# A change to a kernel

A Trainium2 kernel in raw Bass. Each change is traced through the code before it is run; then its result is given, and at the end why.

## The inputs

From the reference program:

~~~python
D_MODEL = 1024
BATCH = 1
SEQ = 256
DEPTH = 2
FOX_HEADS = 4
FOX_HEAD_DIM = 64
MOBA_HEADS = 4
MOBA_HEAD_DIM = 64
MOBA_BLOCK = 256
MOBA_TOPK = 3
MOBA_Q_CHUNK = 32
MLA_HEADS = 8
MLA_NOPE_DIM = 64
MLA_ROPE_DIM = 32
MLA_V_DIM = 64
MLA_Q_RANK = 256
MLA_KV_RANK = 128
ROPE_THETA = 10000.0
T5_BUCKETS = 32
T5_MAX_DISTANCE = 128
Q_BLOCK = 128
D_FF = -(-8 * D_MODEL // (3 * 256)) * 256
RMS_EPS = 1e-6
FOX_W = FOX_HEADS * FOX_HEAD_DIM
MOBA_W = MOBA_HEADS * MOBA_HEAD_DIM
MLA_W = MLA_HEADS * MLA_V_DIM
MIX_WIDTH = FOX_W + MOBA_W + MLA_W
IN_SIZES = (FOX_W, FOX_W, FOX_W, FOX_HEADS, MOBA_W, MOBA_W, MOBA_W, MLA_Q_RANK, MLA_KV_RANK, MLA_ROPE_DIM)
IN_WIDTH = 3 * FOX_W + FOX_HEADS + 3 * MOBA_W + MLA_Q_RANK + MLA_KV_RANK + MLA_ROPE_DIM
DEPTH_2 = 4
CHUNK = 64
N_MIXERS = 3
NORM_EPS = 1e-6
N_SUBLAYER_NORMS = 6
HG_EXPAND = 128
HG_HEADS = D_MODEL // HG_EXPAND
HG_F_DIM = HG_HEADS * HG_EXPAND
HG_V_DIM = D_MODEL // HG_HEADS
HG_BLOCK = 16
HG_MID = HG_BLOCK // 2
def setup_inputs(seed=0):
    out = dict(first_inputs(seed))
    for name, value in second_inputs(seed + 1).items():
        if name != "x":
            out[name + "_2"] = value
    return out
def setup_inputs(seed=0):
    import zlib
    import numpy as np
    out = dict(_drawn_inputs(seed))
    spreads = {}
    factors = {}
    for name, (base, spread) in spreads.items():
        noise = np.random.default_rng([zlib.crc32(name.encode()), seed]).standard_normal(out[name].shape)
        drawn = base * np.exp(spread * noise) if base else spread * noise
        out[name] = __import__('jax').numpy.asarray(drawn.astype(out[name].dtype))
    for name, factor in factors.items():
        out[name] = (out[name] * factor).astype(out[name].dtype)
    return out
~~~

## The kernel

This version passes the check below. Parts that the changes do not touch are left out, as marked.

~~~python
from contextlib import ExitStack, contextmanager
import numpy as np
import concourse.bass as bass
from concourse import mybir
F32 = mybir.dt.float32
F32R = mybir.dt.float32r
U32 = mybir.dt.uint32
ALU = mybir.AluOpType
ACT = mybir.ActivationFunctionType
AXX = mybir.AxisListType.X
P = 128
S = 256
NT = S // P
D = 1024
KD = D // P
# ... lines 16 to 27 left out
ROPE = 32
MLA_QK = HD + ROPE
MLA_H = 8
HB = 16
NHB = P // HB
ADA_W = 2 * D
# ... lines 34 to 56 left out
def constants():
# ... lines 58 to 66 left out
    half = ROPE // 2
    inv = (f(1.0) / (f(10000.0) ** (np.arange(half, dtype=f) / f(half)))).astype(f)
    ang = np.arange(S, dtype=f)[:, None] * inv[None]
    for n, fn in (("cos", np.cos), ("sin", np.sin)):
        c[n] = fn(ang).astype(f).reshape(NT, P, half).transpose(1, 0, 2).reshape(P, -1)
# ... lines 72 to 91 left out
class Steps:
# ... lines 93 to 108 left out
    def at(self, name, back=0):
        if name not in self.table:
            return 1
        sem, value, where = self.table[name]
        mine = {i: reg for i, reg, _ in self.loops}
        for i in where:
            if i not in mine:
                value += (self.trips[i] - 1) * self.per.get((i, sem.name), 0)
        if back:
            value -= back * self.per.get((self.loops[-1][0], sem.name), 0)
        for i in where:
            if i in mine:
                value = mine[i] * self.per.get((i, sem.name), 0) + value
        return value
    def units(self, value, which, ring=None):
        for i, reg, units in self.loops:
            value = reg * (16 * units[which] // ring if ring else units[which]) + value
# ... lines 126 to 132 left out
        before, r, n = dict(self.count), self.r, self.n
# ... lines 134 to 143 left out
def program(nc, A, out, table, per, trips):
    ctx = ExitStack()
    with ctx:
        def sb(name, shape, dt=F32):
            return ctx.enter_context(nc.sbuf_tensor(name, shape, dt))
# ... lines 149 to 160 left out
        ones = sb("ones", [P, P])
# ... lines 162 to 167 left out
        at = [0]
        def m(shape):
            n = int(np.prod(shape))
            v = M[:, at[0]:at[0] + n]
            at[0] += n
            assert at[0] <= M.shape[1], at[0]
            names = "abcd"[:len(shape)]
            if len(shape) == 1:
                return v
            return v.rearrange(f"p ({' '.join(names)}) -> p {' '.join(names)}", **dict(zip(names[1:], shape[1:])))
# ... lines 178 to 181 left out
        Bt = ctx.enter_context(nc.psum_tensor("B", [P, 4, 512], F32))
        B = [Bt[:, i, :] for i in range(4)]
# ... lines 184 to 210 left out
        vector_step, gpsimd_step = sem("vector_step"), sem("gpsimd_step")
# ... lines 212 to 221 left out
        early_summed, tables_loaded, forget_loaded = sem("early_summed"), sem("tables_loaded"), sem("forget_loaded")
# ... lines 223 to 232 left out
        acc = m([ADA_W])
# ... lines 234 to 258 left out
        at[0] = 0
        scan_mask = m([2 * S]); intra = m([4 * P]); cross = m([4 * P // 2]); tile_mask = m([4 * (NHB + 1)])
        hv, hg = m([NT, D]), m([NT, D])
        hq, hf, hk, hl = (m([2, S]) for _ in range(4))
        hb = hf
        osq, hd = (tmp[:, i * 512:i * 512 + 512].rearrange("p (a b) -> p a b", a=2) for i in range(2))
        hstat = m([16])
        q_r, k_r, q_i, k_s = ([m([2, S]) for _ in range(2)] for _ in range(4))
        e_b = m([2, S])
        ends, sums = m([4, NHB + 1]), m([4, NHB + 1])
        gaps, falls = m([4, NHB * NHB]), m([4, NHB * NHB])
        start_fall = m([2, NHB])
        q_x = [m([2, P]) for _ in range(2)]
        far_keys, far_queries, key_end = m([4, P]), m([4, P]), m([2, P])
        ksT, S0, atm = m([2, P]), m([2, P]), m([4, P])
        hgrn_row = m([S])
        ho = xn
        at[0] = 0
        dbias = m([DIFF_H, S])
        cdist = m([S])
        dq, dk = m([DIFF_H, S]), m([DIFF_H, S])
        dv = m([NT, D])
        dss, dp = m([4, S]), m([4, S])
        dt1, dw = m([2, S]), m([2, S])
        dpT = m([3, P])
        dstat = m([4, 32])
        o_hi = [a_both[0][:, 0:2]] + [h_hi[:, 2 * u:2 * u + 2] for u in range(1, 4)]
        o_lo = [a_both[1][:, 0:2]] + [h_lo[:, 2 * u:2 * u + 2] for u in range(1, 4)]
        lamrow = m([4, HD])
        lam2 = m([16])
        diff_row = m([S])
        do = xn
        at[0] = 0
        band = m([4, S + P])
        pu = m([4, NT, CH])
        def pooled_parts(g):
            if g == POOL_ORDER[0]:
                return a_both[0][:, 0:2], a_both[1][:, 0:2]
            return h_hi[:, 2 * g:2 * g + 2], h_lo[:, 2 * g:2 * g + 2]
        rows_c, ident_c = tmp[:, 0:P], tmp[:, P:P + 8]
# ... lines 299 to 306 stand in the diff
            return w[r0:r0 + k * P, :].rearrange("(k p) n -> p k n", p=P)
        hgrn_units = [(g * D + c * CH) for c in range(4) for g in ((1, 0, 2, 3) if c else (2, 3, 1, 0))]
        def gains(p):
            if p[0] in "MF":
                a, b = {"M": (C_MIXA, C_MIXB), "F": (C_FFNA, C_FFNB)}[p[0]]
                return (lambda k: col[:, a + k:a + k + 1]), (lambda k: col[:, b + k:b + k + 1])
            c = C_SUB + (3 * int(p[0]) + "amb".index(p[1])) * KD
            return (lambda k: col[:, c + k:c + k + 1]), None
        def hgrn_bank(t, g):
            return 2 * t if g else 4 + 2 * t
        names = [f"{i}{c}" for i in range(4) for c in "amb"]
        input_of = dict(zip(names, ["F1"] + names))
        next_of = {p: n for n, p in input_of.items()}
        following = dict(zip(["M0", "F0", "M1", "F1"] + names[:-1], ["F0", "M1", "F1"] + names))
        def paired(p):
            return p[0] == "F" or p[1] in "ab" or p in ("0m", "3m")
        def folded(p):
            return p is not None and p[0] not in "MF" and p[1] in "ab"
        def turned_bank(p, t, k):
            if part_of(p) == 2:
                b = ((0, 1) if p in ("0m", "2m", "3m") else (2, 3)) + (4 + 2 * t, 5 + 2 * t)
                return B[b[k // 2]][:, (k % 2) * P:(k % 2) * P + P]
            return B[4 + 2 * t + k // 4][:, (k % 4) * P:(k % 4) * P + P]
        def part_of(p):
            return 2 if unscaled(p) or modulated(p) else 4
        def modulated(p):
            return p in ("F0", "M1", "F1")
        def wide(p, tag):
            return folded(p) and tag in ("second", "loop")
        def unscaled(p):
            return folded(p) or p in UNSCALED_MIXERS
        inverse_row = xn[:, 0, 0:S]
        inverse_diagonal = xn[:, 1, 0:S]
        gate_scaled = xn[:, 0, 2 * S:4 * S]
        low_part = xn[:, 1, 2 * S:4 * S]
        GATE_BANKS, UP_BANKS = (3, 0), (1, 2)
        diff_values, diff_turned = (3, 7, 3, 3), (3, 7, 0, 1)
        def diff_scores(j, g):
            return B[(4 if j < 12 else 0) + g][:, 0:S]
# ... lines 346 to 349 left out
            for other, jobs in jobs_of(p).items():
                if other == place:
                    return before + i
                before += len(jobs)
        def chunks_of(p):
            return [f"c{c}" for c in range(2, NCH - 1)] if jobs_of(p) else ["loop"]
        def tiles_of(v, t):
            return v[:, t * P:t * P + (t + 1) * P]
        def group_banks(kind):
            return {"fox": (5,), "mla": (0, 1), "moba": (2,)}[kind]
        @block.sync
        def _(sp):
            st = steps(sp, output_stored)
            def load(src, k=KD):
                slot = st.r % RING
                sp.wait_ge(unit_split, st.units(st.r + 1, 0))
                st.apart()
                n = src.shape[-1]
                sp.dma_start(shape3(raw[slot][:, 0:k * n], k) if k > 1 else raw[slot][:, 0:n], src)\
                    .then_inc(unit_loaded[slot], 16)
                st.r += 1
                st.n += 1
            def pair_of_blocks(p, w, parts, which):
                for half in range(2):
                    src = wrows(w, half * D // 2, KD // 2).rearrange("p k (m n) -> p k m n", m=parts)
                    slot = st.r % RING
                    dst = raw[slot][:, 0:KD * CH].rearrange("p (k two n) -> p k two n", k=KD // 2, two=2)
                    sp.wait_ge(unit_split, st.units(st.r + 1, 0))
                    sp.dma_start(dst[:, :, 0], src[:, :, which, 0:CH]).then_inc(pair_loaded[half], st.step(f"{p}.pair{half}", pair_loaded[half], 16))
                    sp.dma_start(dst[:, :, 1], src[:, :, which + 1, 0:CH]).then_inc(unit_loaded[slot], 16)
                    st.r += 1
                    st.n += 1
            def pair_of_columns(w, c, n):
                for half in range(2):
                    load(wrows(w, half * D // 2, KD // 2)[:, :, c:c + n], KD // 2)
            def ada_unit(l, third, k):
                load(A["w_ada"][l][k * P:k * P + P, third * ADA_W:third * ADA_W + ADA_W], 1)
                st.n -= 1
            def scale_unit(i):
# ... lines 389 to 395 stand in the diff
                def jobs(place):
                    for n, (what, i) in enumerate(jobs_of(p).get(place, ()), job_number(p, place, 0) or 0):
                        slot = n % RING
                        if n >= RING:
                            sp.wait_ge(job_summed, n - RING + 1)
                        if n == 0 or p == "F1":
                            sp.wait_ge(vector_step, st.at(f"M{p[1]}.x1"))
                        if what in ("gate", "scale"):
                            layer, c = (int(p[1]), 2 * ADA_W + D) if what == "gate" else (1, 2 * ADA_W)
                            src = A["w_ada"][layer][2 * i * P:2 * i * P + 2 * P, c:c + D].rearrange("(k p) n -> p k n", p=P)
                            sp.dma_start(shape3(job_raw[slot], 2), src).then_inc(job_loaded[slot], 16)
                        else:
                            src = A["w_ada"][1][i * P:i * P + P, what * ADA_W:what * ADA_W + ADA_W]
                            sp.dma_start(job_raw[slot], src).then_inc(job_loaded[slot], 16)
                def gate(i):
                    load(wgu[:, bass.ds(i * CH, CH)].rearrange("(k p) n -> p k n", p=P))
                def up(i):
                    load(wgu[:, bass.ds(i * CH + FF, CH)].rearrange("(k p) n -> p k n", p=P))
                def down(i):
                    load(wdn[bass.ds(i * CH, CH), :].rearrange("(k p) n -> p k n", p=P), 2)
                pair_of_blocks(p, wgu, 2, 0)
                gate(1)
                up(1)
                down(0)
                if jobs_of(p):
                    for c in range(1, NCH - 1):
                        jobs(f"E{c}")
                        gate(c + 1)
                        jobs(f"A{c}")
                        up(c + 1)
                        down(c)
                    jobs(f"E{NCH - 1}")
                else:
                    with st.loop(p, NCH - 3, STEP_UNITS) as j:
                        gate(j + 2)
                        up(j + 2)
                        down(j + 1)
                    gate(NCH - 1)
                    up(NCH - 1)
# ... lines 435 to 439 left out
            def early_unit(k):
                i = k - EARLY_DIRECT
                sp.dma_start(early_raw[i], A["w_ada"][0][k * P:k * P + P, 0:ADA_W]).then_inc(early_loaded[i], 16)
# ... lines 443 to 446 left out
            for t in range(NT):
                sp.dma_start(x[:, t, :], A["x"][0, t * P:t * P + P, :]).then_inc(x_loaded, st.step("x.loaded", x_loaded, 16))
            for k in EARLY_SUMMED:
                early_unit(k)
            for l in range(LAYERS):
# ... lines 452 to 456 left out
                for e in MIX_LOADS[l]:
# ... lines 458 to 466 left out
                    if l == 0 and e == "v_f":
                        for dst, src in ((tri.rearrange("p a b -> p (a b)"), A["K_tri"]), (cs[:, 0].rearrange("p a b -> p (a b)"), A["K_cos"]),
                                         (cs[:, 1].rearrange("p a b -> p (a b)"), A["K_sin"]), (causal, A["K_causal"])):
                            sp.dma_start(dst, src).then_inc(tables_loaded, st.step("tables", tables_loaded, 16))
# ... lines 471 to 495 left out
            for t in range(NT):
                sp.wait_ge(vector_step, st.at(f"3b.x{t}"))
                sp.dma_start(out[0, t * P:t * P + P, :], x[:, t, :]).then_inc(output_stored, st.step(f"out{t}", output_stored, 16))
            sp.wait_ge(output_stored, st.at("out1"))
        @block.tensor
        def _(pe):
# ... lines 502 to 509 left out
            def unit(rounded=False, half=None):
                if half:
                    pe.wait_ge(scalar_step, st.at(f"{half}.lead.rounded"))
# ... lines 513 to 520 left out
            def stationary(o, name, ready=None, kt=KD, halfway=None):
                hi, lo = unit()
                for c in range(2):
                    if halfway and c:
                        halfway()
                    for k in range(kt):
                        if ready and c == 0 and k % 4 == 0:
                            pe.wait_ge(vector_step, st.at(f"{ready}.h{NT - 1}.{k // 4}"))
                        s = slice(k * CH + c * P, k * CH + c * P + P)
# ... lines 530 to 532 left out
            def stationary_wide(banks, name, halfway=None):
                hi, lo = unit()
                for c in range(2):
                    if halfway and c:
                        halfway()
                    for k in range(KD):
                        s = slice(k * CH + c * P, k * CH + c * P + P)
# ... lines 540 to 542 left out
            def rounded_first(o, name, halfway=None):
                split = st.units(st.r + 1 + RING, 0)
                hi, lo = unit(True)
                part = lambda k, c: slice(k * CH + c * P, k * CH + c * P + P)
# ... lines 547 to 557 left out
            def moving(os, name, n, lh, ll, kt, stride, halfway=None, by=lambda v: v):
                hi, lo = unit()
                for t in range(NT):
                    if halfway and t:
                        halfway()
                    for c, (o, w) in enumerate(os[t]):
                        for k in range(kt):
                            s = slice(k * stride + c * 512, k * stride + c * 512 + w)
# ... lines 566 to 573 left out
            def into_y_tile(t, hi, lo, lh, ll, first, last, follower=None, halfway=None):
                for k in range(2):
                    if halfway and k:
                        halfway()
                    for c in range(2):
                        if follower and k == 1:
                            turned_input(follower, 0, c)
                        s = slice(k * D + c * 512, k * D + c * 512 + 512)
# ... lines 582 to 603 left out
            def idle_products(n, bank):
                for _ in range(n):
                    pe.matmul(bank[:, 0:P], ident[:, :], ones[:, :], start=True, stop=True)
# ... lines 607 to 617 left out
            def first_pair_folded(p, banks, names):
                units = [unit(), unit(half=p)]
                rounded, split = st.units(st.n, 1), st.units(st.r + RING, 0)
                first, second = (by_tokens(w, half, banks) for half, w in enumerate(units))
# ... lines 622 to 627 left out
                pe.wait_ge(vector_step, st.at(f"{p}.lead.half"))
# ... lines 629 to 644 left out
            def first_pair(p, banks, names, n=2 * CH):
                if modulated(p):
# ... lines 647 to 649 left out
                    if p == "M1":
                        pe.wait_ge(job_summed, st.at("M1.acc_scale"))
                        sum_columns("M1.cols_scale", acc_scale, B[banks[1]])
                    else:
                        idle_products(6, spare)
# ... lines 655 to 660 left out
                    idle_products(5, spare)
# ... lines 662 to 665 left out
                else:
                    units = [unit(True)]
                    split = st.units(st.r + RING, 0)
                    pe.wait_ge(vector_step, st.at(f"{p}.lead.half"))
# ... lines 670 to 678 left out
            def next_columns(p):
                if p == "F0":
                    pe.wait_ge(vector_step, st.at("F0.post"))
                    pe.wait_ge(job_summed, st.at("M1.acc0"))
                    sum_columns("M1.cols0", acc_next, B[3])
                    return
                if p == "M0":
                    pe.wait_ge(st.sem_of("M0.acc1"), st.at("M0.acc1"))
                    sum_rows("M0.rows1", acc[:, 0:D], (0, 1))
                pe.wait_ge(vector_step, st.at(f"{p}.ob3"))
                sum_columns(f"{p}.cols1", acc[:, D:2 * D], B[3])
            def by_tokens(w, half, banks, n=2 * CH):
                hi, lo = w
                def work(t, ready, part=None, ks=range(KD // 2)):
                    out = B[banks[t]][:, 0:n]
                    for i in ks:
                        k = half * KD // 2 + i
                        if ready and k % part_of(ready) == 0:
                            pe.wait_ge(vector_step, st.at(f"{ready}.h{t}.{k // part_of(ready)}"))
                        s = slice(i * n, i * n + n)
# ... lines 699 to 708 left out
            def stationary_half(o, w, c, name=None):
                hi, lo = w
                for k in range(KD):
                    s = slice(k * CH + c * P, k * CH + c * P + P)
# ... lines 713 to 715 left out
            def moving_half(o, w, t, name=None):
                hi, lo = w
                for k in range(KD):
                    s = slice(k * CH, k * CH + CH)
# ... lines 720 to 780 left out
            def mixer1(l):
# ... lines 782 to 786 left out
                def at(e):
                    st.r = first + MIX_LOADS[l].index(e)
# ... lines 789 to 801 left out
                if l == 0:
                    idle_products(4, B[7])
# ... lines 804 to 823 left out
                def scores(j):
# ... lines 825 to 837 left out
                    for t in range(NT):
                        o, qs, w = tiles_of(B[j % 2], t), slice(t * P, t * P + P), (t + 1) * P
# ... lines 840 to 890 left out
                def dense(s):
# ... lines 892 to 914 left out
                    elif s == 11:
# ... lines 916 to 918 left out
                        if l:
                            pe.wait_ge(st.sem_of(f"{p}.acc1"), st.at(f"{p}.acc1"))
                            sum_rows(f"{p}.rows1", acc[:, 0:D], (6, 7))
# ... lines 922 to 925 left out
                for s in range(19):
# ... lines 927 to 929 left out
                    if s == 17 and l == 0:
                        pe.wait_ge(vector_step, st.at("M0.acc2"))
                        sum_columns("M0.cols2", tmp, B[7])
                    elif s == 17:
                        pe.wait_ge(vector_step, st.at(f"{p}.m14"))
                        idle_products(6, B[0])
# ... lines 936 to 961 left out
            def sum_columns(name, src, o, by=ones[:, :], which=None):
                for k in range(src.shape[1] // P) if which is None else which:
                    mm = pe.matmul(o[:, k:k + P], src[:, k * P:k * P + P], by, start=True, stop=True)
                mm.then_inc(tensor_step, st.step(name))
            def hgrn(p):
# ... lines 967 to 976 left out
                def near_scores(c):
# ... lines 978 to 983 left out
                    for h in range(2):
                        for t in range(NT):
                            ts = slice(t * P, t * P + P)
# ... lines 987 to 996 left out
                def far_scores(c):
# ... lines 998 to 1002 left out
                    for i in range(4):
                        h, t = divmod(i, NT)
                        half = slice(i * P // 2, i * P // 2 + P // 2)
                        late = q_i[c % 2][:, h, t * P:t * P + P].rearrange("p (b two j) -> p b two j", two=2, j=HB)[:, :, 1, :]
                        pe.matmul(B[bo][:, half].rearrange("p (b j) -> p b j", j=HB), k_s[c % 2][:, h, t * P:t * P + P], late,
# ... lines 1008 to 1083 left out
            def diff(p):
                units = {}
                def half(e, c):
# ... lines 1087 to 1094 left out
                def scores(j):
# ... lines 1096 to 1102 left out
                    for g in range(2):
                        part = slice(g * HD, g * HD + HD)
# ... lines 1105 to 1155 left out
                half("k0", 0)
                half("k0", 1)
# ... lines 1158 to 1160 left out
                for s in range(19):
                    for e in dense.get(s, ()):
                        half(e[0:2], "ab".index(e[2]))
# ... lines 1164 to 1175 left out
                    if s == 16:
                        pe.wait_ge(vector_step, st.at(f"{p}.m15"))
                        idle_products(7, B[0])
# ... lines 1179 to 1185 left out
            def pooling(p):
# ... lines 1187 to 1198 left out
                pe.wait_ge(scalar_step, st.at(f"{p}.p{second}.ev"))
                for g in (first, second, third):
                    banded(g)
                tokens(fourth)
                hi, lo = unit()
                for g in POOL_ORDER:
                    if g == second:
                        banded(fourth)
                    pe.wait_ge(vector_step, st.at(f"{p}.pt{g}"))
                    for c in range(2):
                        for k in range(2):
                            s = slice((2 * g + k) * CH + c * P, (2 * g + k) * CH + c * P + P)
                            parts = pooled_parts(g)
                            mm = mm3(B[g][:, c * S:c * S + S], hi[:, s], lo[:, s], tokens_of(parts[0][:, k]), tokens_of(parts[1][:, k]), k == 0, k == 1)
                    if g != POOL_ORDER[-1]:
                        mm.then_inc(tensor_step, st.step(f"{p}o.tr{g}"))
                g = POOL_ORDER[-1]
                mm.then_inc(unit_multiplied, st.step(f"{p}o.tr{g}", unit_multiplied))
                for n in (0, 2):
                    pair = POOL_ORDER[n:n + 2]
                    into_y_pair(p, [f"{p}.out{v}" for v in pair],
                                [(h_hi[:, 2 * v:2 * v + 2], h_lo[:, 2 * v:2 * v + 2]) for v in pair], n == 0, n == 2,
                                lambda t, i: None if t else pe.wait_ge(vector_step, st.at(f"{p}o.h{pair[i]}")))
            def bias_rows():
                pe.wait_ge(gpsimd_step, st.at("t5.lhs"))
                pe.wait_ge(t5_loaded, st.at("t5.loaded"))
                for h in range(4):
                    mm = pe.matmul(B[h][:, 0:T5_W], t5_lhs[0:33, h * P:h * P + P], bucket[0:33, :],
                                   start=True, stop=True)
                mm.then_inc(tensor_step, st.step("t5.rows"))
            def columns(name, n, b, src):
                pe.wait_ge(st.sem_of(f"{name}.loaded"), st.at(f"{name}.loaded"))
                st.apart()
                pe.transpose(B[b][:, 0:n], src[0:n, :], ident[0:n, 0:n]).then_inc(tensor_step, st.step(f"{name}.T"))
            pe.wait_ge(c_loaded, st.at("c.loaded"))
            pe.transpose(B[4][:, 0:8], rows_c[0:8, :], ident_c[0:8, 0:8]).then_inc(tensor_step, st.step("c.T"))
            pe.wait_ge(scalar_step, st.at("c.col"))
            pe.wait_ge(early_loaded[0], 16)
# ... lines 1237 to 1256 stand in the diff
                    columns("L1", 27, 2, rows)
                elif c == 2:
                    columns("V", 96, 3, rows_v)
                    pe.wait_ge(scalar_step, st.at("L1.col"))
                    columns("W", 43, 2, rows_w)
                elif c == 4:
                    pe.wait_ge(scalar_step, st.at("W.col"))
                    pe.wait_ge(job_summed, st.at("F0.acc2"))
                    sum_rows("F0.rows2", acc[:, D:2 * D], (2, 3))
            def gate_of_last(c):
                if c == 6:
                    pe.wait_ge(job_summed, st.at("F1.acc2"))
                    sum_rows("F1.rows2", acc[:, D:2 * D], (2, 3))
            mixer1(0)
            ffn("F0", between_chunks)
            mixer1(1)
            ffn("F1", gate_of_last)
            pe.wait_ge(vector_step, st.at("F1.post"))
            for i in range(4):
                ffn(f"{i}a")
                (hgrn, diff, pooling)[i % 3](f"{i}m")
                ffn(f"{i}b")
        @block.scalar
        def _(act):
            st = steps(act, scalar_step)
            def hi(n):
                act.wait_ge(unit_loaded[st.r % RING], st.units(16 * (st.r // RING + 1), 0, RING))
                act.wait_ge(unit_multiplied, st.units(st.n + 1, 1))
                act.activation(w_hi[st.n % RING][:, 0:n], raw[st.r % RING][:, 0:n], ACT.Copy).then_inc(unit_rounded, 1)
                st.r += 1
                st.n += 1
            def hi_lead(p, n):
                if paired(following[p]):
                    act.wait_ge(pair_loaded[0], st.at(f"{following[p]}.pair0"))
                hi(n)
            def wait_pair(p):
                if paired(p):
                    act.wait_ge(pair_loaded[1], st.at(f"{p}.pair1"))
            def hi_half(p, n, half):
                if half == 0:
# ... lines 1297 to 1299 left out
                s = slice(half * n // 2, half * n // 2 + n // 2)
                i = act.activation(w_hi[st.n % RING][:, s], raw[st.r % RING][:, s], ACT.Copy)
                if half == 0:
# ... lines 1303 to 1309 left out
            def square(name, i, src):
                st.apart()
                act.drain()
                act.activation(junk[:, 0:src.shape[-1]], src, ACT.Square, accum_out=stat[:, 0, i:i + 1]).then_inc(scalar_step, st.step(name))
# ... lines 1314 to 1386 left out
            def ffn(p, lead, after=lambda c: None):
                def move_low(p, tag, which, banks):
                    for c in range(2):
                        mm = copy(low_part[:, c * S:c * S + S], B[banks[c]][:, S:2 * S])
                    mm.then_inc(scalar_step, st.step(f"{p}.{tag}.{which}_low"))
# ... lines 1392 to 1681 left out
            def diff(p):
# ... lines 1683 to 1691 left out
                def move_turned(j):
# ... lines 1693 to 1696 left out
                    s = slice(t * P, (2 * t + 1) * P)
# ... lines 1698 to 1749 left out
            def pooling(p):
                def first_values(u, which):
                    act.wait_ge(unit_multiplied, st.at(f"{p}.p{second}"))
                    for t, b in enumerate((first, second)):
                        mm = act.activation(pu[:, u, t], which(B[b]), ACT.Identity, scale=stat[:, 2, t:t + 1])
# ... lines 1755 to 1844 left out
        def _(dve):
# ... lines 1846 to 1851 left out
            def lo_first(p, n):
# ... lines 1853 to 1856 left out
                lo_part(0, n // 2).then_inc(vector_step, st.step(f"{p}.lead.half"))
# ... lines 1858 to 1883 left out
            def boundary(done, p, n=0, factor=1.0, lead=0):
                def post_norm(t):
# ... lines 1886 to 1889 left out
                    for c in range(2):
                        s = slice(c * 512, c * 512 + 512)
# ... lines 1892 to 1897 left out
                def post_norm_halves(t):
# ... lines 1899 to 1902 left out
                    for g in range(2):
                        s = slice(g * 512, g * 512 + 512)
# ... lines 1905 to 1908 left out
                    for g in range(2):
                        s = slice(g * 512, g * 512 + 512)
# ... lines 1911 to 1966 left out
            def ffn(p, lead, after=lambda c: None):
                def jobs(place):
                    for n, (what, i) in enumerate(jobs_of(p).get(place, ()), job_number(p, place, 0) or 0):
# ... lines 1970 to 1973 left out
                        if what in ("gate", "scale"):
                            o, tag = (acc[:, D:2 * D], f"{p}.even{i}") if what == "gate" else (acc_scale, f"M1.scale_even{i}")
# ... lines 1976 to 1984 left out
                        else:
                            o = acc if what else acc_next
                            if i == 0:
                                dve.wait_ge(bias_loaded, st.at("M1.bias1" if what else "M1.bias_scale"))
                            dve.scalar_tensor_tensor(o, v, col[:, C_C + i:C_C + i + 1], o, ALU.mult, ALU.add)\
                                .then_inc(job_summed, st.step(f"M1.acc{what}", job_summed))
                def join(tag, which, banks):
                    dve.wait_ge(scalar_step, st.at(f"{p}.{tag}.{which}_low"))
                    for c in range(2):
                        s = slice(c * S, c * S + S)
                        i = tt(gate_scaled[:, s], B[banks[c]][:, 0:S], low_part[:, s], ALU.add)
                    i.then_inc(vector_step, st.step(f"{p}.{tag}.{which}_joined"))
                    dve.wait_ge(vector_step, st.at(f"{p}.{tag}.{which}_joined"))
# ... lines 1998 to 2050 left out
                dve.wait_ge(unit_multiplied, st.at(f"{p}.last.up"))
                tt(halves(tmp[:, 2 * S:4 * S]), shuffled(tmp[:, 0:2 * S]), shuffled(B[1]), ALU.mult)\
                    .then_inc(vector_step, st.step(f"{p}.last.mul"))
                dve.wait_ge(scalar_step, st.at(f"{p}.last.ahi"))
                tt(last_rows[1], tmp[:, 2 * S:4 * S], last_rows[0].bitcast(F32), ALU.subtract)\
                    .then_inc(vector_step, st.step(f"{p}.last.act"))
                if lead:
                    lo(lead)
            def lead_out():
                for _ in range(3):
                    lo(2 * D)
            def rest_out():
                lo(2 * D)
                lo(LEAD)
            LEAD, MIX_LEAD = KD * CH, KD // 2 * LATENTS
            def mac(p, third, k, o):
                if k == 0:
                    dve.wait_ge(bias_loaded, st.at(f"{p}.bias{third}"))
                dve.wait_ge(unit_loaded[st.r % RING], st.units(16 * (st.r // RING + 1), 0, RING))
                dve.wait_ge(unit_split, st.units(st.r + RING, 0))
                dve.scalar_tensor_tensor(o, raw[st.r % RING][:, 0:ADA_W], col[:, C_C + k:C_C + k + 1], o,
                                                 ALU.mult, ALU.add).then_inc(unit_split, st.step(f"{p}.acc{third}", unit_split))
                st.r += 1
            def first_mac(k):
                dve.wait_ge(unit_loaded[st.r % RING], st.units(16 * (st.r // RING + 1), 0, RING))
                dve.wait_ge(unit_split, st.units(st.r + RING, 0))
                v, c = raw[st.r % RING][:, 0:ADA_W], col[:, C_C + k:C_C + k + 1]
                i = dve.scalar_tensor_tensor(acc, v, c, acc, ALU.mult, ALU.add) if k else ts(acc, v, c, None)
                i.then_inc(unit_split, st.step("M0.ring", unit_split))
                st.r += 1
            def early_mac(i):
                k = EARLY_SUMMED[i]
                dve.wait_ge(early_loaded[k - EARLY_DIRECT], 16)
                if i:
                    dve.wait_ge(early_summed, i)
                else:
                    dve.wait_ge(unit_split, st.at("M0.ring"))
                v, c = early_raw[k - EARLY_DIRECT], col[:, C_C + k:C_C + k + 1]
                if i < len(EARLY_SUMMED) - 1:
# ... lines 2090 to 2097 stand in the diff
                tt(col[:, C_PART:C_PART + KD], B[3][:, 0:KD], col[:, C_BIAS:C_BIAS + KD], ALU.add).then_inc(vector_step, st.step("M0.part.0"))
                dve.scalar_tensor_tensor(col[:, C_PART + KD:C_PART + 2 * KD], B[3][:, KD:2 * KD], 1.0,
                                         col[:, C_BIAS + KD:C_BIAS + 2 * KD], ALU.add, ALU.add).then_inc(vector_step, st.step("M0.part.1"))
            def first_half_modulation(g):
                dve.wait_ge(vector_step, st.at("M0.part.1"))
                dve.wait_ge(tensor_step, st.at(f"M0.cols0.{g}"))
                s = lambda c: slice(c + 4 * g, c + 4 * g + 4)
                tt(col[:, s(C_PART + KD)], B[2 - g][:, s(KD)], col[:, s(C_PART + KD)], ALU.add)
                tt(col[:, s(C_MIXB)], B[2 - g][:, s(0)], col[:, s(C_PART)], ALU.add)
                dve.drain()
                tt(col[:, s(C_MIXA)], col[:, s(C_PART + KD)], col[:, s(C_MIX)], ALU.mult).then_inc(vector_step, st.step(f"M0.ada0.{g}"))
            def first_modulation(l):
                dve.wait_ge(scalar_step, st.at(f"L{l}.col"))
                dve.wait_ge(tensor_step, st.at(f"M{l}.cols0"))
                ts(col[:, C_MIXB:C_MIXB + KD], B[3][:, 0:KD], 1.0, None)
                dve.scalar_tensor_tensor(col[:, C_MIXA:C_MIXA + KD], B[3][:, KD:2 * KD], 1.0, col[:, C_MIX:C_MIX + KD],
                                         ALU.add, ALU.mult).then_inc(vector_step, st.step(f"M{l}.ada0"))
            def ffn_scale(p, cols, o):
                dve.wait_ge(tensor_step, st.at(f"{p}.{cols}"))
                dve.scalar_tensor_tensor(col[:, C_FFNA:C_FFNA + KD], o[:, 0:KD], 1.0,
                                         col[:, C_FFN:C_FFN + KD], ALU.add, ALU.mult).then_inc(vector_step, st.step(f"{p}.ada2"))
            def next_columns(p):
                if p == "M1":
                    first_modulation(1)
                    return
                l = p[1]
                dve.wait_ge(tensor_step, st.at(f"M{l}.cols1"))
                ts(col[:, C_FFNB:C_FFNB + KD], B[3][:, 0:KD], 1.0, None).then_inc(vector_step, st.step(f"M{l}.ada1"))
            def gate_gain(p, g, rows, gains, banks):
                dve.wait_ge(tensor_step, st.at(rows))
                dve.wait_ge(st.sem_of(gains), st.at(gains))
                for c in range(2):
                    tt(g[:, c * 512:c * 512 + 512], g[:, c * 512:c * 512 + 512], B[banks[c]], ALU.mult)\
                        .then_inc(vector_step, st.step(f"{p}.post"))
            def mixer1(l):
                p = f"M{l}"
                first = st.r - 2
                def at(e):
                    st.r = first + MIX_LOADS[l].index(e)
# ... lines 2137 to 2139 left out
                def mac_of(i):
                    if l == 0:
                        at(f"m{i}")
                        mac(p, 1, i, acc)
# ... lines 2144 to 2301 left out
            def hgrn(p):
# ... lines 2303 to 2306 left out
                def forget(c):
# ... lines 2308 to 2312 left out
                    tt(halves_pair(hf), shuffled_pair(B[0]), halves_pair(spread(hgrn_row, slice(0, P))), ALU.mult).then_inc(vector_step, st.step(f"{p}.f{c}.ev"))
# ... lines 2314 to 2343 left out
                def products(c):
                    i = c % 2
                    dve.wait_ge(unit_multiplied, st.at(f"{p}.q{c}"))
                    tt(halves_pair(hq), shuffled_pair(B[1]), halves_pair(spread(hgrn_row, slice(0, P))), ALU.mult).then_inc(vector_step, st.step(f"{p}.q{c}.ev"))
# ... lines 2348 to 2364 left out
                def far(c):
# ... lines 2366 to 2368 left out
                    shape = lambda v: v.rearrange("p (b j) -> p b j", j=HB)
                    dve.copy_predicated(late, shape(cross.bitcast(U32)), shape(B[1 if c == 3 else 5][:, 0:2 * P])).then_inc(vector_step, st.step(f"{p}.level{c}"))
# ... lines 2371 to 2447 left out
            def diff(p):
# ... lines 2449 to 2456 left out
                def move_keys(u):
                    dve.wait_ge(unit_multiplied, st.at(f"{p}.k{u}"))
                    b = B[(0, 2, 2, 0)[u]]
                    tt(halves_pair(dk[:, 2 * u:2 * u + 2, :]), shuffled_pair(b), halves_pair(spread(diff_row, slice(0, P))), ALU.mult)\
# ... lines 2461 to 2610 left out
            for i in range(len(EARLY_SUMMED)):
# ... lines 2612 to 2655 left out
        def _(pool):
            st = steps(pool, gpsimd_step)
            def rms(name, after, i0, i1, n, i2=1):
                pool.wait_ge(scalar_step, st.at(after))
                st.apart()
                a = slice(i0, i1, i2)
# ... lines 2662 to 2674 left out
            def unshifted(p, t):
                for g in range(4):
                    unshifted_part(p, t, g)
            def unshifted_part(p, t, g):
                c = C_MIXB if p[0] == "M" else C_FFNB
                b = col[:, c:c + KD]
                n = part_of(p)
                pool.wait_ge(scalar_step, st.at(f"{p}.hh{t}.{g}"))
                pool.tensor_tensor(shape3(xn[:, t, n * g * P:n * g * P + n * P], n),
                                   h_hi[:, n * g:n * g + n, t, :].bitcast(F32),
                                   b[:, n * g:n * g + n].unsqueeze(2).to_broadcast([P, n, P]), ALU.subtract)\
                    .then_inc(gpsimd_step, st.step(f"{p}.unshifted{t}.{g}"))
            def boundary(post, p):
                for t in range(NT):
# ... lines 2689 to 2694 left out
                    if modulated(p):
                        for g in (2 * t, 2 * t + 1):
                            unshifted_part(p, 0, g)
# ... lines 2698 to 2720 left out
            def group_norm(p, kind):
                n, a, b = GROUPS[kind]
                both = slice(n, n + 4, 3)
# ... lines 2724 to 2731 left out
            def mixer1(l):
# ... lines 2733 to 2762 left out
                half = ROPE // 2
                for tag, v, heads in (("q", qlat, MLA_H), ("k", None, 1)):
                    if v is None:
                        x1 = lat[:, :, 384:384 + half]
                        x2 = lat[:, :, 384 + half:384 + ROPE]
                        o1, o2 = krot[:, :, 0:half], krot[:, :, half:ROPE]
                        c_, s_ = cs[:, 0], cs[:, 1]
                        r = [m_[:, 0:NT * half].rearrange("p (t d) -> p t d", t=NT) for m_ in rot]
                    else:
                        x1, x2 = v[:, :, :, HD:HD + half], v[:, :, :, HD + half:]
                        o1, o2 = x1, x2
                        c_, s_ = (cs[:, i].unsqueeze(2).to_broadcast([P, NT, heads, half]) for i in range(2))
# ... lines 2775 to 2788 left out
            def hgrn(p):
# ... lines 2790 to 2793 left out
                for c in range(4):
# ... lines 2795 to 2799 left out
                    def scaled(o, v, by):
                        return pool.tensor_tensor(o, v, by.unsqueeze(3).to_broadcast([P, o.shape[1], o.shape[2], HB]), ALU.mult)
# ... lines 2802 to 2836 left out
                    pool.dma_start(lamrow.rearrange("p a b -> p (a b)"), A["diff_lambda_2"].rearrange("a b c -> a (b c)").to_broadcast([P, 4 * HD]))\
                        .then_inc(vectors_loaded, st.step(f"{p}.const", vectors_loaded, 16))
                else:
                    pool.dma_start(band.rearrange("p a b -> p (a b)"), A["K_band"])\
                        .then_inc(vectors_loaded, st.step(f"{p}.const", vectors_loaded, 16))
            def layer_vectors(l, name):
                for v, r, k in (("g_mix_pre", 0, 8), ("g_ffn_pre", 8, 8), ("g_group", 16, 8), ("g_q_lat", 24, 2),
                                ("g_kv_lat", 26, 1)):
                    pool.dma_start(rows[r:r + k, :], vec(A[v], l))\
                        .then_inc(vectors_loaded, st.step(f"{name}.{v}", vectors_loaded, 16))
                st.alias(f"{name}.loaded", f"{name}.g_kv_lat")
            def forget_row(l):
                pool.dma_start(bforget, A["b_forget"][l:l + 1, :].to_broadcast([P, 4]))\
                    .then_inc(forget_loaded, st.step(f"L{l}.forget", forget_loaded, 16))
            pool.memset(half_power[:, :], -0.5)
            pool.memset(ones[:, :], 1.0).then_inc(gpsimd_step, st.step("half"))
            pool.dma_start(rows[27:43, :], A["b_ada"][0:1, 0:ADA_W].rearrange("a (k p) -> (a k) p", p=P))\
                .then_inc(vectors_loaded, st.step("L0.bias", vectors_loaded, 16))
            layer_vectors(0, "L0")
            pool.wait_ge(gpsimd_step, st.at("half"))
            pool.memset(t5_lhs[32:33, :], NEG).then_inc(gpsimd_step, st.step("t5.masked"))
            pool.wait_ge(t5_loaded, st.at("t5.loaded"))
            pool.wait_ge(gpsimd_step, st.at("t5.masked"))
            for h in range(4):
                d = pool.tensor_copy(t5_lhs[0:32, h * P:h * P + P], lat[0:32, 0, h:h + 1].to_broadcast([32, P]))
            d.then_inc(gpsimd_step, st.step("t5.lhs"))
            pool.wait_ge(gpsimd_step, st.at("t5.lhs"))
            def gain_row(name, g, l):
                v = A["g_mix_post" if name[0] == "M" else "g_ffn_post"]
                pool.dma_start(post[g][:, :], v[l:l + 1, :].to_broadcast([P, D]))\
                    .then_inc(post_gain_loaded[g], st.step(f"{name}.gain", post_gain_loaded[g], 16))
            boundary(None, "M0")
            pool.memset(logf, 0.0)
            pool.memset(qf, 0.0)
            pool.memset(kf, 0.0)
            pool.memset(km, 0.0).then_inc(gpsimd_step, st.step("zeros.all"))
            pool.wait_ge(gpsimd_step, st.at("zeros.all"))
            for v, even, odd in ((qf, 96, 32), (kf, HD, 0)):
                pool.memset(v[even:even + 1, 0:4:2, :], 1.0)
# ... lines 2876 to 2888 stand in the diff
            pool.wait_ge(t5_moved, st.at("t5.out"))
            pool.dma_start(t5_bias, skew[:, 0:P * T5_W].rearrange("h (p j) -> p h j", j=T5_W)[:, :, P - 1:P - 1 + S])\
                .then_inc(t5_returned, st.step("t5.bias", t5_returned, 16))
            gain_row("M0", 0, 0)
            gain_row("F0", 1, 0)
            mixer1(0)
            boundary("M0", "F0")
            pool.wait_ge(tensor_step, st.at("M0.cols1"))
            acc_bias(2, 0, acc)
            pool.wait_ge(vector_step, st.at("M0.x1"))
            gain_row("M1", 0, 1)
            acc_bias(0, 1, acc_next)
            scale_bias()
            layer_vectors(1, "L1")
            forget_row(1)
            pool.wait_ge(vector_step, st.at("F0.h1.3"))
            for i in range(4):
                for j in range(3):
                    pool.dma_start(rows_v[(3 * i + j) * 8:(3 * i + j) * 8 + 8, :],
                                   A["norm_gains_2"][i, 2 * j:2 * j + 1, :].rearrange("a (k p) -> (a k) p", p=P))\
                        .then_inc(gains_loaded, st.step("W.loaded", gains_loaded, 16))
            for v, r, k in (("hgrn_lb_raw_2", 0, 32), ("hgrn_gnorm_2", 32, 2), ("diff_subln_2", 34, 1),
                            ("pool_scale_2", 35, 8)):
                pool.dma_start(rows_w[r:r + k, :], A[v].rearrange("a (k p) -> (a k) p", p=P))\
                    .then_inc(gains_loaded, st.step("W.loaded", gains_loaded, 16))
            st.alias("V.loaded", "W.loaded")
            pool.wait_ge(tensor_step, st.at("F0.rows2"))
            acc_bias(1, 1, acc)
            boundary("F0", "M1")
            pool.wait_ge(vector_step, st.at("F0.x1"))
            gain_row("F1", 1, 1)
            mixer1(1)
            boundary("M1", "F1")
            pool.wait_ge(tensor_step, st.at("M1.cols1"))
            acc_bias(2, 1, acc)
            def post_gain(s):
                i, j = divmod(s, 3)
                if s >= 2:
# ... lines 2927 to 2944 left out
def kernel(**inputs):
# ... lines 2946 to 2949 left out
    def build(table, per, trips):
        nc = _bacc.Bacc("TRN2", target_bir_lowering=False, num_devices=1)
        A = {k[3:]: nc.dram_tensor(k, a.shape, mybir.dt.from_np(a.dtype), kind="ExternalInput").ap()
# ... lines 2953 to 2961 left out
~~~

## The check

Each version is built for the chip and then run in the instruction-level simulator with its race detector on. The run must end, and the outputs must be finite and agree with the reference within bounds. A version can fail by a data race, a semaphore race, a deadlock, NaN or inf, wrong values, a read of memory that it has not written, or a refusal by the build. The simulator fills memory that was never written with NaN and refuses most reads of bytes that still belong to an earlier tile.

## Change 1, to the kernel above

~~~diff
--- before.py
+++ after.py
@@ -299,8 +299,6 @@
         bucket = tmp[:, 3 * P:3 * P + T5_W]
         rows_v, rows_w = (xn[:, 1, i * P:i * P + P] for i in range(2))
         EARLY_DIRECT, EARLY_SUMMED = 3, (4, 5, 6, 7)
-        def half_columns(v, g):
-            return v.rearrange("p (a b) -> p a b", a=2)[:, :, g * (v.shape[1] // 4):(g + 1) * (v.shape[1] // 4)]
         def cols(w, c0, n):
             return w[:, c0:c0 + n].rearrange("(k p) n -> p k n", p=P)
         def wrows(w, r0, k):
@@ -389,7 +387,7 @@
                 c = 2 * ADA_W
                 src = A["w_ada"][0][2 * i * P:2 * i * P + 2 * P, c:c + D].rearrange("(k p) n -> p k n", p=P)
                 if i == 0:
-                    sp.wait_ge(early_summed, len(EARLY_SUMMED) + 1)
+                    sp.wait_ge(early_summed, len(EARLY_SUMMED) + 3)
                     sp.wait_ge(tensor_step, st.at("M0.direct"))
                 sp.dma_start(shape3(scale_raw[i], 2), src).then_inc(scale_loaded[i], 16)
             def ffn(p, wgu, wdn):
@@ -1237,20 +1235,25 @@
             sum_columns("M0.direct", early_raw[0], B[3], col[:, C_C + EARLY_DIRECT:C_C + EARLY_DIRECT + 1].to_broadcast([P, P]))
             pe.wait_ge(t5_loaded, st.at("t5.loaded"))
             columns("L0", 43, 2, rows)
+            pe.wait_ge(gpsimd_step, st.at("half"))
+            idle_products(10, B[7])
             pe.wait_ge(vector_step, st.at("M0.part.1"))
             bias_rows()
             for t in range(NT):
+                idle_products(5, B[7])
                 pe.wait_ge(scalar_step, st.at(f"M0.xn{t}"))
                 for k in range(KD):
                     mm = pe.transpose(B[4 + 2 * t + k // 4][:, (k % 4) * P:(k % 4) * P + P], xn[:, t, k * P:k * P + P], ident[:, :])
                     if k % 4 == 3:
                         mm.then_inc(tensor_step, st.step(f"M0.tr{t}.{k // 4}"))
             pe.wait_ge(scalar_step, st.at("t5.ev"))
+            idle_products(12, B[0])
             pe.wait_ge(gpsimd_step, st.at("zeros"))
             st.r += RING
             for g in range(2):
-                pe.wait_ge(early_summed, len(EARLY_SUMMED) + g)
-                sum_columns(f"M0.cols0.{g}", acc, B[2 - g], which=[k + 4 * g for k in (0, 1, 2, 3, 8, 9, 10, 11)])
+                for a in range(2):
+                    pe.wait_ge(early_summed, len(EARLY_SUMMED) + 2 * g + a)
+                    sum_columns(f"M0.cols0.{g}", acc, B[2 - g], which=[k + 4 * g + KD * a for k in range(4)])
             pe.wait_ge(vector_step, st.at("M0.ada0.1"))
             def between_chunks(c):
                 if c == 1:
@@ -2090,8 +2093,9 @@
                     dve.scalar_tensor_tensor(acc, v, c, acc, ALU.mult, ALU.add).then_inc(early_summed, 1)
                 else:
                     for g in range(2):
-                        o = half_columns(acc, g)
-                        dve.scalar_tensor_tensor(o, half_columns(v, g), c, o, ALU.mult, ALU.add).then_inc(early_summed, 1)
+                        for a in range(2):
+                            s = slice(a * D + g * 512, a * D + g * 512 + 512)
+                            dve.scalar_tensor_tensor(acc[:, s], v[:, s], c, acc[:, s], ALU.mult, ALU.add).then_inc(early_summed, 1)
             def direct_part():
                 dve.wait_ge(scalar_step, st.at("L0.col"))
                 dve.wait_ge(tensor_step, st.at("M0.direct"))
@@ -2876,13 +2880,12 @@
                 d = pool.memset(v[odd:odd + 1, 1:4:2, :], 1.0)
             d.then_inc(gpsimd_step, st.step("zeros"))
             pool.wait_ge(gpsimd_step, st.at("zeros"))
-            unshifted_part("M0", 1, 0)
+            for t, g in ((1, 0), (0, 1), (1, 1)):
+                unshifted_part("M0", t, g)
             pool.wait_ge(vector_step, st.at("M0.h0.0"))
             pool.memset(tmp[:, :], 0.0).then_inc(gpsimd_step, st.step("M0.zero_scale"))
             pool.wait_ge(gpsimd_step, st.at("M0.zero_scale"))
             pool.dma_start(tmp[0:1, :], A["b_ada"][0:1, 2 * ADA_W:2 * ADA_W + D]).then_inc(scale_bias_loaded, 16)
-            unshifted_part("M0", 0, 1)
-            unshifted_part("M0", 1, 1)
             pool.wait_ge(tensor_step, st.at("M0.cols0.1"))
             acc_bias(1, 0, acc)
             forget_row(0)
~~~

### Trace

1. The hunks in order:
 - Setup: `half_columns` is deleted.
 - Sync, `scale_unit`: the wait on `early_summed` goes from 4+1=5 to 4+3=7.
 - Tensor: a wait on `gpsimd_step` for "half"; 10 idle products into B[7]; 5 more into B[7] on each trip of the `xn` loop; 12 into B[0] after "t5.ev". The `M0.cols0.g` sums are split in two calls each, with waits 4+2g+a.
 - Vector, `early_mac`: the last unit is issued as four contiguous 512-column operations instead of two operations on a split view.
 - Gpsimd: `unshifted_part` for (0,1) and (1,1) moves ahead of the `tmp` memset and the scale-bias DMA.

2. Count of `early_summed`. `EARLY_SUMMED` has 4 entries. Trips i=0,1,2 each add 1, so the value is 3. Trip i=3 waits for `early_summed >= 3`, then issues (g,a) = (0,0),(0,1),(1,0),(1,1), giving 4,5,6,7. Only the Vector engine raises it in the printed lines. Tensor waits 4+2g+a = 4,5,6,7 in the same order. Sync waits for 7, which is the final value, so it can be reached, and it means every read of `early_raw` by these operations is complete before `scale_raw` is filled. The other read it needs finished, `M0.direct`, is still waited for.

3. Do the columns match? Vector writes `slice(a * D + g * 512, ... + 512)`: 0:512, 1024:1536, 512:1024, 1536:2048. Tensor reads k + 4g + 8a for k in 0..3, times 128: g=0,a=0 gives 0:512; g=0,a=1 gives 8..11, 1024:1536; g=1,a=0 gives 4..7, 512:1024; g=1,a=1 gives 12..15, 1536:2048. Each wait covers exactly the slice just written. The old view for g=0 was 0:512 and 1024:1536, so the arithmetic and the coverage of all 2048 columns are unchanged.

4. Are the four Vector operations safe against the previous accumulate on `acc`? A same-engine read after write on the Vector engine needs a wait or an explicit drain; the Trainium skill's Vector engine page names a semaphore as one cure. `dve.wait_ge(early_summed, i)` with i=3 supplies it, and the four slices are disjoint from one another. All operands are SBUF float32 of 512 elements at equal partitions, plus a `[P,1]` scalar; this is legal.

5. Does splitting `sum_columns` damage the overlapping outputs? Each product writes `o[:, k:k + P]`, every column holding the same sum, so column k keeps its value only if later calls use larger k. For g=0 the order is 0,1,2,3, then 8,9,10,11; for g=1 it is 4..7, then 12..15. Both ascend. The last write of the first call, k=3, covers 3..130, and k=8 then covers 8..135. Columns 0..3 and 8..11 end correct in B[2], and 4..7 and 12..15 in B[1]. `first_half_modulation` reads `s(0)` and `s(KD)`, exactly those. Each product has start and stop set, so no accumulation bits matter.

6. The name `M0.cols0.g` is now stepped twice. Does a reader see the first or the second value? `st.step` is already repeated under one name for "x.loaded", for "tables" and for `{p}.post` in `gate_gain`, and those waits are used as completion of the whole series: the final `wait_ge(vector_step, st.at("F1.post"))` covers both halves. The body of `step` is left out, but this use requires the last value. The Vector read of B[2-g] therefore follows the a=1 call. Gpsimd's `acc_bias(1, 0, acc)` waits for `M0.cols0.1`, hence the last read of `acc`. Tensor products complete in program order, so g=0 is also done then.

7. Operands of the idle products. `ones` is read whole: `pool.memset(ones...)` raises `gpsimd_step` at "half", with no wait before it, and the new Tensor wait precedes the first idle product. `ident` is read whole. Its load is left out; the earlier `columns("L0", 43, 2, rows)` reads `ident[0:43, 0:43]` after the `t5_loaded` wait, and the transposes of `xn` read all of it. That leaves only the question whether the transposes' `scalar_step` wait carried the ident load. The wait on `t5_loaded` stands immediately in front of the first use of `ident`, distinct from `ident_c`, so one load of the tensor covers both.

8. B[7]. Output is columns 0:128. The first 10 go in before any printed use of B[7]. The early results are in B[4] (c.T), B[3] (direct) and B[2] (L0). In the loop, trip t=0 writes B[7] before transposes into B[4],B[5]; trip t=1 writes B[7] before transposes into B[6],B[7]. A reader of B[7] waits for `M0.tr1.1`, issued later on the same in-order engine. No idle product into B[7] stands between `tr1.1` and its readers in this segment. Row and column tile are full, so no row-tile conflict arises.

9. B[0]. `bias_rows` writes B[0..3] and raises "t5.rows" once. The 12 idle products follow `wait_ge(scalar_step, st.at("t5.ev"))`. Does that cover the reader of B[0]? The evacuation itself is left out. The same wait is what protects B[1] and B[2] for the `cols0` sums, and a ScalarE queue is strict FIFO; if it moves the banks in any single step, B[0] is included. The next users of B[0] are Tensor writes, ordered by the queue.

10. Gpsimd move. `unshifted_part("M0", t, g)` waits for `M0.hh{t}.{g}`, then reads `h_hi` and `col` and writes `xn[:, t, 4gP:...]`. These waits and writes are unchanged. Could (0,1) or (1,1) wait on something that now comes later? `hh*.1` needs the transposes and `M0.ada0.1`, which needs `cols0.1`, `early_summed` at 7, "zeros" and "t5.ev". None of these depends on "M0.zero_scale" or `scale_bias_loaded`; "zeros" is raised above the block. The Vector `h` steps get their subtrahends earlier rather than later. No printed cycle closes; the Scalar and Vector lines between are left out.

11. The `tmp` memset comes later. It still waits for `M0.h0.0`, hence after `bucket` was read by `bias_rows`, and the DMA still waits for the memset. The consumer of `tmp` waits on `scale_bias_loaded`, which follows both. The delay opens no new pair of accesses in the printed lines.

12. `half_columns` had its printed uses only in `early_mac`, now replaced. The new Tensor wait for "half" cannot block, since that memset stands at the front of the Gpsimd queue. No allocation grows.

13. Weighing: counts, slices, output order and engine order all close. The riskiest new access is the write of idle products into B[0] after the t5 rows, closed by `pe.wait_ge(scalar_step, st.at("t5.ev"))`; next is the moved Gpsimd wait, closed by "zeros" standing above it. The forecast is that the version passes, with some doubt left to the unprinted evacuation and boundary lines.

Verdict before the run: it passes the check (chance of passing: 88 in 100).

### Result

The version passed the check. It also gave the right result on a Trainium2 chip.

## Why change 1 passed

A near version failed with a data race:

~~~text
RaceCondition: Single-core race (core 0)
READ(ones) without proper synchronization with prior op WRITE(ones) which is Pool instruction #6, but this READ is only synchronized with Pool instructions through #4.
Prior Instruction I-18645 :  PL Memset out=[dt.float32@ones_set:[[128, 128], [1, 128]]] mode=Const constant=1065353216  update:S[gpsimd_step]++1
Current Instruction I-1030 :  PE Matmult out=[dt.float32@Y_set+1536:[[2048, 128], [1, 128]]] in=[dt.float32@ones_set:[[128, 128], [1, 128]], dt.float32@ident_set:[[128, 128], [1, 128]]] start_tensor_calc=True stop_tensor_calc=True tile_size=(128, 128) tile_position=(0, 0) 
~~~

From that version to this one:

~~~diff
--- before.py
+++ after.py
@@ -1236,4 +1236,5 @@
             pe.wait_ge(t5_loaded, st.at("t5.loaded"))
             columns("L0", 43, 2, rows)
+            pe.wait_ge(gpsimd_step, st.at("half"))
             idle_products(10, B[7])
             pe.wait_ge(vector_step, st.at("M0.part.1"))
~~~

The easiest break was the first read of `ones` on the Tensor engine. `idle_products(10, B[7])` multiplies `ident` by `ones`, and `ones` is filled by `pool.memset(ones[:, :], 1.0).then_inc(gpsimd_step, st.step("half"))`. The added `pe.wait_ge(gpsimd_step, st.at("half"))` stands right before those products and orders the fill ahead of them.

The near version differs by that one line. Its message names the pair: the Pool Memset with `constant=1065353216` (the bits of 1.0) that writes `ones`, and a PE Matmult reading `ident` and `ones`. The read was synchronized with Pool only through #4, while the memset is #6. So the waits already above it, among them `t5_loaded` and those inside `columns`, did not reach the fill. The deciding rule comes from the message: a read on one engine of what another engine wrote needs a wait that covers the write. The Trainium skill agrees that engines are ordered only through semaphores.

The finer handover of `acc` holds as well. Vector raises `early_summed` to 4, 5, 6, 7, one per 512-column slice, and Tensor waits for the same values before reading the same slices, so no product reads a slice before its sum.

The trace in hindsight. The forecast was right. Step 7 decided it: it tied the new wait to the memset of `ones`, the pair in the near version's message. Steps 2, 3 and 5 recount correctly: 4 to 7, equal slices, ascending columns.

Step 13 is false in "the riskiest new access is the write of idle products into B[0]": the access shown to fail without its guard is the read of `ones`.

The `ident` load (step 7), the body of `st.step` (6), the t5 evacuation (9), B[7]'s use (8) and the Scalar and Vector boundary lines (10) rested on left-out lines. The simulator pass settles them for the checker; the chip result was also right.

To carry over. When filler products are inserted early on the Tensor engine, check for each operand, constants such as `ones` included, that a wait above them covers the increment raised by the instruction that fills it.
